# A change to a kernel

A Trainium2 kernel in raw Bass. Each change is traced through the code before it is run; then its result is given, and at the end why.

## The inputs

From the reference program:

~~~python
D_MODEL = 1024
BATCH = 1
SEQ = 512
DEPTH = 2
DEC_BATCH = 8
DEC_SEQ = 8
PAST_LEN = 4096
PAGE_SIZE = 128
POOL_WIDTH = D_MODEL // 2
POOL_WINDOWS = (2, 4, 8, 16)
POOL_GROUPS = len(POOL_WINDOWS)
POOL_GROUP_DIM = POOL_WIDTH // POOL_GROUPS
POOL_BUF = max(POOL_WINDOWS) - 1
RET_WIDTH = D_MODEL - POOL_WIDTH
RET_HEADS = 4
RET_HEAD_DIM = RET_WIDTH // RET_HEADS
RET_CHUNK = 128
ROPE_BASE = 10000.0
IN_WIDTH = POOL_WIDTH + 4 * RET_WIDTH
N_EXPERT_GROUPS = 4
EXPERTS_PER_GROUP = 4
N_EXPERTS = N_EXPERT_GROUPS * EXPERTS_PER_GROUP
EXPERT_TOP_K = 2
D_EXPERT = D_MODEL // 4
RMS_EPS = 1e-6
GN_EPS = 1e-5
kernel_name = "hybrid_pool_retention_hmoe_step"
_drawn_inputs = setup_inputs
def setup_inputs(seed: int = 0) -> dict:
    key = jax.random.key(seed)
    ks = jax.random.split(key, 20)
    f32 = jnp.float32
    nrm = lambda k, s, sc: jax.random.normal(k, s, f32) * sc
    return {
        "x_prompt": nrm(ks[0], (BATCH, SEQ, D_MODEL), 1.0),
        "x_sample": nrm(ks[1], (DEC_BATCH, DEC_SEQ, D_MODEL), 1.0),
        "cache_pool": nrm(ks[2], (DEPTH, DEC_BATCH, POOL_BUF, POOL_WIDTH), 1.0),
        "state_ret": nrm(ks[3], (DEPTH, DEC_BATCH, RET_HEADS, RET_HEAD_DIM, RET_HEAD_DIM), 0.5),
        "norm_mix": 1.0 + nrm(ks[4], (DEPTH, D_MODEL), 0.02),
        "w_in": nrm(ks[5], (DEPTH, D_MODEL, IN_WIDTH), D_MODEL ** -0.5),
        "w_pool": nrm(ks[6], (DEPTH, POOL_GROUPS, POOL_GROUP_DIM, POOL_GROUP_DIM), POOL_GROUP_DIM ** -0.5),
        "pool_scale": 1.0 + nrm(ks[7], (DEPTH, POOL_WIDTH), 0.1),
        "ret_gn": 1.0 + nrm(ks[8], (DEPTH, RET_WIDTH), 0.02),
        "w_out": nrm(ks[9], (DEPTH, D_MODEL, D_MODEL), D_MODEL ** -0.5),
        "norm_ffn": 1.0 + nrm(ks[10], (DEPTH, D_MODEL), 0.02),
        "w_router_group": nrm(ks[11], (DEPTH, D_MODEL, N_EXPERT_GROUPS), D_MODEL ** -0.5),
        "b_router_group": nrm(ks[12], (DEPTH, N_EXPERT_GROUPS), 0.01),
        "w_router_expert": nrm(ks[13], (DEPTH, D_MODEL, N_EXPERTS), D_MODEL ** -0.5),
        "b_router_expert": nrm(ks[14], (DEPTH, N_EXPERTS), 0.01),
        "w_gate": nrm(ks[15], (DEPTH, N_EXPERTS, D_MODEL, D_EXPERT), D_MODEL ** -0.5),
        "w_up": nrm(ks[16], (DEPTH, N_EXPERTS, D_MODEL, D_EXPERT), D_MODEL ** -0.5),
        "w_down": nrm(ks[17], (DEPTH, N_EXPERTS, D_EXPERT, D_MODEL), D_EXPERT ** -0.5),
        "norm_final": 1.0 + nrm(ks[18], (D_MODEL,), 0.02),
    }
def setup_inputs(seed=0):
    import zlib
    import numpy as np
    out = dict(_drawn_inputs(seed))
    spreads = {}
    factors = {'ret_gn': 3.214, 'b_router_group': 2.782, 'b_router_expert': 11.819, 'norm_final': 8.385}
    for name, (base, spread) in spreads.items():
        noise = np.random.default_rng([zlib.crc32(name.encode()), seed]).standard_normal(out[name].shape)
        drawn = base * np.exp(spread * noise) if base else spread * noise
        out[name] = __import__('jax').numpy.asarray(drawn.astype(out[name].dtype))
    for name, factor in factors.items():
        out[name] = (out[name] * factor).astype(out[name].dtype)
    return out
~~~

## The kernel

This version passes the check below. Parts that the changes do not touch are left out, as marked.

~~~python
from contextlib import ExitStack
import numpy as np
import concourse.bass as bass
from concourse import mybir
ALU = mybir.AluOpType
ACT = mybir.ActivationFunctionType
AX = mybir.AxisListType
F32 = mybir.dt.float32
F32R = mybir.dt.float32r
BF16 = mybir.dt.bfloat16
I32 = mybir.dt.int32
U32 = mybir.dt.uint32
P = 128
D = 1024
SEQ, DECB, DECS, PAST = 512, 8, 8, 4096
NL = 2
KC = D // P
NT = 5
LAST = NT - 1
NSAMP = DECB * DECS
# ... lines 21 to 34 left out
ROOT_AT = (8, RAW + NT)
LOOP0, LOOP1 = 5, 14
AHEAD = 3
WOUT = [(1, k) for k in range(4)] + [(0, k) for k in range(8)] + [(1, k) for k in range(4, 8)]
# ... lines 39 to 45 stand in the diff
CST_LOADS = len(CST_AT) + 4
EPS_RMS, EPS_GN = 1e-6, 1e-5
OUT_OF_RANGE = 1000000.0
NO_ROW = 16 * P
def constant_tables():
# ... lines 51 to 59 left out
    scale = f(P) ** f(-0.5)
    def decay(chunk):
# ... lines 62 to 64 left out
        return np.where(same[:, None, :], e, 0).astype(f) * scale
    def row_eps(chunk):
        return EPS_GN * np.exp(-2.0 * ((p % chunk) + 1.0).astype(f)[:, None] * log_g[None])
    def kdecay(chunk):
        return np.exp((chunk - 1.0 - (p % chunk)).astype(f)[:, None] * log_g[None]) * scale
    def kdecay_sample(first):
        late = np.where(np.arange(NH) >= first, f(DECS), f(0))[None]
        return np.exp(((DECS - 1.0 - (p % DECS)).astype(f)[:, None] - late) * log_g[None]) * scale
# ... lines 73 to 75 left out
    seq_mask = (p[:, None] // DECS == np.arange(DECB)[None]) & (p[:, None] < NSAMP)
    valid = np.ones((P, NT), f)
    valid[NSAMP:, LAST] = 0
    parts = {
        "ident": np.eye(P), "inv": np.broadcast_to(invc[None], (P, NH, 16)),
# ... lines 81 to 94 left out
    at, cols, n = {}, [], 0
    for k, a in parts.items():
# ... lines 97 to 99 left out
        cols.append(a)
# ... lines 101 to 104 left out
    return at, np.concatenate(cols, 1).astype(f), tri.astype(f), chunk
def build(nc, a, o):
# ... lines 107 to 110 left out
    ctx = ExitStack()
    with ctx:
# ... lines 113 to 124 left out
        gain = tile("gain", [P, D])
# ... lines 126 to 204 left out
        both = route("both", [P, 2, NT, NE], BF16)
# ... lines 206 to 218 left out
        ss = tile("ss", [P, NT])
        ss2 = tile("ss2", [P, NT])
        ssb = tile("ssb", [P, NT])
        rms = tile("rms", [P, NT])
        rstd = tile("rstd", [P, NT])
# ... lines 224 to 229 left out
        eps = tile("eps", [P, 2])
# ... lines 231 to 234 left out
        s0_end = [tile(f"s0_end{h}", [P, DECB, P], off=s0_at[h]) for h in range(LATE)]
        kv_end = tile("kv_end", [P, 2 * LATE, P], off=region + 32 * 1024)
# ... lines 237 to 240 left out
        xn = [[tile(f"xm{t}", [P, D], off=e0 + 4096 * t) for t in range(NT)],
              [tile(f"xf{t}", [P, D], off=(r12, r12 + 4096, d_at, s0_at[0], s0_at[1])[t]) for t in range(NT)]]
# ... lines 243 to 254 left out
        turnB = tile("turnB", [P, SEQ], off=s0_at[1] + 2048)
        on = [heads_tile(f"on{t}", d_at + 2048 * t if t < LAST else r12 + 10 * 1024) for t in range(NT)]
        vb = [tile(f"vb{i}", [P, DECB, P], off=(d_at, d_at + 4096, gn_at, d_at + 4096)[i]) for i in range(NH)]
        gu3_at, dn3_at = (s0_at[0], d_at), (gn_at, region + 4096 * 8)
        wgu3 = [tile(f"wgu3_{h}", [P, KC // 2, 2 * F], off=gu3_at[h]) for h in range(2)]
# ... lines 260 to 266 stand in the diff
        def sem(name):
            return ctx.enter_context(nc.semaphore(name))
        cst_ld = sem("cst_ld"); row_ld = [sem(f"row_ld{t}") for t in range(NT)]; gain_ld = sem("gain_ld"); gcol_ld = sem("gcol_ld")
        small_ld = sem("small_ld"); raw_ld = [sem(f"raw_ld{i}") for i in range(RAW)]
        s0_ld = [sem(f"s0_ld{h}") for h in range(NH)]; gu_ld = [[sem(f"gu_ld{s}_{h}") for h in range(2)] for s in range(3)]
# ... lines 272 to 278 left out
        ready0 = sem("ready0"); still_set = sem("still_set"); sq_done = sem("sq_done"); rms_done = sem("rms_done"); xn_done = sem("xn_done")
# ... lines 280 to 298 left out
        comb = sem("comb"); gdiag_done = sem("gdiag_done"); sum_mm = sem("sum_mm")
# ... lines 300 to 309 left out
        ident = c("ident")
# ... lines 311 to 317 left out
        def q_turned(h, t):
            return qT[:, h, 0:NSAMP] if t == LAST else z[:, h, OFFS["q"], t * P:(t + 1) * P]
        def keys_there(L, t):
            return (NT + 1) * L + (NT + 1 if t == LAST else t + 1)
        def over(ap, n, dim=1):
            v = ap.unsqueeze(dim)
            shape = list(v.shape)
# ... lines 325 to 328 left out
        HI_LAST, LO_LAST = slice(SEQ, SEQ + NSAMP), slice(SEQ + NSAMP, TOK)
        def hi_cols(t):
            return HI_LAST if t == LAST else slice(t * P, (t + 1) * P)
        def lo_part(hi, lo, t):
            return (hi, LO_LAST) if t == LAST else (lo, slice(t * P, (t + 1) * P))
        def tokens(t):
            return NSAMP if t == LAST else P
# ... lines 336 to 345 left out
        def mix_lo_done(L):
            return 15 * L - 1
        def ffn_hi_done(L):
            return 15 * L + KC
# ... lines 350 to 356 stand in the diff
            return COMBS * (L - 1) + 5
        def early_there(eng, L, t):
            if t == 1:
                eng.wait_ge(gu3_ld[0], 32 * (L + 1))
# ... lines 361 to 415 left out
            return isinstance(e, int) and e == 0
        def second(e):
            return isinstance(e, int) and e == 1
        def final(e):
# ... lines 420 to 426 stand in the diff
        def tr_bank(n, i):
            return ps[(4 if n % 2 else 5) + i % 3][:, :]
        XMM_STEPS = (3, 11, 15)
        def rows_turned(L, e, half):
# ... lines 431 to 433 left out
        def step_done(eng, S):
# ... lines 435 to 441 left out
            else:
                i = s - WIN_STEPS
                if i in XMM_STEPS:
                    eng.wait_ge(xmm, 3 * NT * L + NT * (XMM_STEPS.index(i) + 1))
                else:
                    eng.wait_ge(wpe, 48 * L + 35 + i + 1 - sum(j < i for j in XMM_STEPS))
        block = ctx.enter_context(nc.Block())
        @block.sync
        def _(sp):
            def load_x(t):
                if t < LAST:
                    sp.dma_start(x[:, t, :], a["x_prompt"][0, t * P:(t + 1) * P, :]).then_inc(row_ld[t], 16)
                else:
                    sp.dma_start(x[0:NSAMP, LAST, :], a["x_sample"].rearrange("b s d -> (b s) d")).then_inc(row_ld[LAST], 16)
            def load_gain(n):
                if n:
                    sp.wait_ge(xn_done, 5 * n)
                src = a["norm_final"] if n == NL else a["norm_ffn"][n]
                sp.dma_start(gain[:, :], src.partition_broadcast(P)).then_inc(gain_ld, 16)
# ... lines 461 to 484 left out
            def overflow(L):
# ... lines 486 to 488 left out
                with sp.If(n > P):
# ... lines 490 to 498 left out
                    for t in range(NT):
                        sp.dma_start(back[t][0:tokens(t), :], y_d[t * P:t * P + tokens(t), :]).then_inc(v["ld"], 16)
# ... lines 501 to 514 left out
            def early_rows(L):
# ... lines 516 to 518 left out
                for t in range(NT):
                    sp.dma_start(back[t][0:tokens(t), :], y_d[t * P:t * P + tokens(t), :]).then_inc(gu3_ld[0] if t == 1 else early_ld[min(t, 1)], 16)
            def late_rows(L, t):
                dst = back[LAST][NSAMP:P, :] if t == LAST and L + 1 == NL else term(t, 1)[0:tokens(t), :]
                sp.dma_start(dst, y_d[TOK + t * P:TOK + t * P + tokens(t), :]).then_inc(row_ld[t], 16)
            def store_states(L):
                for h in range(LATE):
                    sp.wait_ge(s_new, LATE * L + h + 1)
                    sp.dma_start(o["new_ret_sample"][L, h], s0_end[h][:, :, :]).then_inc(s0_st, 16)
            def load_cols(k):
                sp.dma_start(x_in[:, k, :], a["x_cols"][k]).then_inc(raw_ld[k % RAW], 16)
            def load_cst(i):
                cols = slice(cst_cuts[i], cst_cuts[i + 1])
                sp.dma_start(cst[:, cols], a["cst"][:, cols]).then_inc(cst_ld if i else small_ld, 16)
# ... lines 533 to 554 left out
            for L in range(NL):
                for s in range(RAW, WIN_STEPS):
# ... lines 557 to 566 left out
                    if s == 20:
# ... lines 568 to 570 left out
                        sp.dma_start(o["new_pool_sample"][L, :, BUF - DECS:BUF, :], unat[0:NSAMP, LAST, :]).then_inc(upool_st, 16)
# ... lines 572 to 578 left out
                sp.dma_start(kv_d[:, 0:LATE, :], kd[0][0:NSAMP, 0:LATE, :]).then_inc(late_st, 16)
                sp.dma_start(kv_d[:, LATE:2 * LATE, :], heads(zq(LAST, "v"))[0:NSAMP, 0:LATE, :]).then_inc(late_st, 16)
# ... lines 581 to 618 left out
                for h in range(LATE):
                    sp.dma_start(s0_end[h][:, :, :], a["state_ret"][L, h]).then_inc(gain_ld, 16)
                sp.dma_start(kv_end[0:NSAMP, :, :], kv_d).then_inc(gain_ld, 16)
# ... lines 622 to 637 left out
            sp.wait_ge(row_ld[FINAL[-1]], 16 + 16 * NL)
# ... lines 639 to 645 left out
        def _(pool):
# ... lines 647 to 651 left out
            pool.memset(eps[:, 0:1], EPS_RMS).then_inc(ready0, 1)
            pool.memset(eps[:, 1:2], EPS_GN).then_inc(ready0, 1)
# ... lines 654 to 676 left out
            def window(L, g):
# ... lines 678 to 681 left out
                for r in range(g + 1):
# ... lines 683 to 685 left out
                    pool.tensor_tensor(dst[:, lo:UW], src[:, lo:UW], src[:, lo - n:UW - n], ALU.add).then_inc(win_done, 1)
# ... lines 687 to 707 left out
            for L in range(NL):
# ... lines 709 to 742 left out
                for half in range(2):
                    cols = slice(512 * half, 512 * half + 512)
                    pool.wait_ge(xw, 15 * L + NT * (1 + half) + NT)
                    if half == 0:
                        pool.wait_ge(sq_done, 16 * L + 2 * NT)
                    else:
                        pool.wait_ge(sq_done, 16 * L + 3 * NT + 1)
                    pool.tensor_tensor(xn[1][LAST][0:NSAMP, cols], x[0:NSAMP, LAST, cols], gain[0:NSAMP, cols], ALU.mult).then_inc(xg_done, 1)
# ... lines 751 to 795 left out
        def o_hi(eng, L, t):
            eng.wait_ge(on_tr, NT * L + t + 1)
            eng.activation(hT[:, NH:KC, hi_cols(t)], heads(ps[B_ON[t % 2]][:, :])[:, :, 0:tokens(t)], ACT.Copy).then_inc(ohi, 1)
        @block.scalar
        def _(sc):
            def table(func):
                i = (ACT.Sqrt, ACT.Exp, ACT.Silu).index(func)
                sc.activation(warm[:, i:i + 1], eps[:, 0:1], func)
            def mix_square(L, t):
                x_there(sc, L, t)
                sc.activation(xn[0][t][:, :], x[:, t, :], ACT.Square, accum_out=ss[:, t:t + 1]).then_inc(sq_done, 1)
            def mix_root(L):
                sc.wait_ge(sq_done, 16 * L + NT)
                sc.activation(rms[:, :], ss[:, :], ACT.Sqrt, bias=eps[:, 0:1], scale=1.0 / D).then_inc(rms_done, 1)
            def mix_hi(L, t, halves=range(2)):
                for half in halves:
                    i = 2 * t + half
                    sc.wait_ge(tr_done, 20 * L - 10 + i + 1)
                    sc.activation(hT[:, 4 * half:4 * half + 4, hi_cols(t)],
                                  tr_bank(0, i).rearrange("p (k c) -> p k c", k=4)[:, :, 0:tokens(t)], ACT.Copy).then_inc(hi_done, 1)
            def ffn_square(L, t, half):
# ... lines 817 to 819 left out
                cols = slice(512 * half, 512 * half + 512)
                sc.activation(xn[1][t][:, cols], x[:, t, cols], ACT.Square, accum_out=(ss, ss2)[half][:, t:t + 1]).then_inc(sq_done, 1)
            def ffn_first_half(L):
                sc.wait_ge(sq_done, 16 * L + 2 * NT)
                sc.activation(ssb[:, :], ss[:, :], ACT.Identity, bias=eps[:, 0:1], scale=1.0 / D).then_inc(sq_done, 1)
            def ffn_root(L, t):
                sc.wait_ge(sq_done, 16 * L + 2 * NT + t + 2)
                sc.activation(rms[:, t:t + 1], ss2[:, t:t + 1], ACT.Sqrt, bias=ssb[:, t:t + 1], scale=1.0 / D).then_inc(rms_done, 1)
# ... lines 828 to 830 left out
            def xn_out(L, t):
                sc.wait_ge(xn_done, NT * L + t + 1)
                n = tokens(t)
                sc.dma_start(xn_d[t * P:t * P + n, :], xn[1][t][0:n, :]).then_inc(xn_st, 16)
            def scaled_rows(L):
                sc.wait_ge(xg_done, 2 * (L + 1))
                sc.wait_ge(rstd_done, 2 * L + 2)
                sc.activation(xn[1][LAST][0:NSAMP, :], xn[1][LAST][0:NSAMP, :], ACT.Copy, scale=rstd[0:NSAMP, LAST:NT]).then_inc(xn_done, 1)
            def late_state(L, h, n):
                sc.wait_ge(skv_mm, 6 * L + LATE_STEPS.index((h, n)) + 1)
                sc.activation(s_out[h - LATE][:, 4 * n:4 * n + 4, :], ps[B_LATE[h - LATE][n]][:, :].rearrange("p (b e) -> p b e", b=4),
                              ACT.Copy, scale=float(chunk_decay[1][h])).then_inc(s_late, 1)
            def gate_diagonals():
                sc.wait_ge(gain_ld, end_loads(NL - 1))
                for j, t in enumerate(BY_PE):
                    for k in range(2):
                        if t == LAST:
                            rows = slice(NSAMP * k, NSAMP * k + NSAMP)
                            sc.activation(gdiag[rows, j, 0, 0:NSAMP], ident[rows, rows], ACT.Copy, scale=gate_end[rows, :]).then_inc(gdiag_done, 1)
                        else:
# ... lines 851 to 871 stand in the diff
                    last = sc.activation(s0_end[h][:, 4 * n:4 * n + 4, :], ps[B_END[h][n]][:, :].rearrange("p (b e) -> p b e", b=4),
                                         ACT.Copy, scale=float(chunk_decay[1][h]))
                last.then_inc(s_new, 1)
            def w_hi(L, s):
                S = W_STEPS * L + s
                raw_there(sc, L, s)
                if S >= SPL:
                    step_done(sc, S - SPL)
                if s < WIN_STEPS:
                    sc.activation(wh[S % SPL][:, :], raw[S % RAW][:, :], ACT.Copy, scale=gcol[:, 0, L, s % KC:s % KC + 1]).then_inc(whi, 1)
                else:
                    sc.activation(wh[S % SPL][:, :], raw[S % RAW][:, :], ACT.Copy).then_inc(whi, 1)
            def z_evac(L, g, tiles):
                for t in tiles:
# ... lines 886 to 891 left out
                    by = 1.0 if g == 1 and t < LAST else rstd[:, t:t + 1]
                    sc.activation(dst, ps[m % ZB][:, :], func, scale=by).then_inc(z_part if t == LAST else zfree[m % ZB], 1)
# ... lines 894 to 918 left out
            def rows_hi(L, e, halves=range(2)):
                for half in halves:
                    ks = slice(4 * half, 4 * half + 4)
                    if first(e) and half == 0:
                        sc.wait_ge(t_mm, rows_turned(L, e, 0) - 1)
                        sc.activation(hgTh[:, 0:2, :], ps[3][:, 0:2 * P].rearrange("p (k c) -> p k c", k=2), ACT.Copy).then_inc(hg_hi, 1)
                        ks = slice(2, 4)
# ... lines 926 to 963 left out
            def pool_u(L, g):
# ... lines 965 to 971 left out
                sc.activation(samp[:, :, 16:24], ps[7][:, 0:NSAMP].rearrange("p (b s) -> p b s", b=DECB), ACT.Copy).then_inc(uT_done, 1)
            def pool_hi(L, g):
                sc.wait_ge(small_ld, 96 * L + 64)
                sc.wait_ge(yp_done, NH * L + g + 1)
                sc.activation(hP[:, g, 0:SEQ], ps[6][:, :], ACT.Copy, scale=pscale[:, g:g + 1]).then_inc(phi, 1)
                sc.activation(hP[:, g, HI_LAST], ps[7][:, 0:NSAMP], ACT.Copy, scale=pscale[:, g:g + 1]).then_inc(phi, 1)
# ... lines 978 to 986 left out
            def key_decay(L, t):
# ... lines 988 to 990 left out
                for h in range(NH):
                    dst = kd_late[:, h - LATE, :] if t == LAST and h >= LATE else kd[t % 2][:, h, :]
                    last = sc.activation(dst, zq(t, "k")[:, h * P:(h + 1) * P], ACT.Copy,
                                         scale=c("kdec", 1 + NL)[:, 1 + L if t == LAST else 0, h:h + 1])
                last.then_inc(kd_done, 1)
            def group_root(L, t):
                sc.wait_ge(gn_st, NT * L + t + 1)
                sc.activation(gnrt[:, :], gnv[:, :], ACT.Sqrt).then_inc(gn_rt, 1)
            def first_hi(k):
                raw_there(sc, 0, k)
                sc.activation(hT[:, k, 0:SEQ + NSAMP], x_in[:, k, :], ACT.Copy).then_inc(hi_done, 1)
            sc.dma_start(raw[0][:, :], a["w_in"][0, 0:P, 0:PW]).then_inc(raw_ld[0], 16)
            sc.wait_ge(ready0, 4)
            for L in range(NL):
# ... lines 1005 to 1085 left out
                sc.activation(name_p[:, :, :], both[:, :, :, :].rearrange("p k t e -> p (k t) e"), ACT.Copy,
                              scale=c("pair", 2 * NT)[:, 0, 0:1]).then_inc(names_p, 1)
# ... lines 1088 to 1104 left out
                with sc.If(n > P):
                    with sc.Fori(1, (NT - 1) * NE + 1) as i:
# ... lines 1107 to 1115 left out
                        sc.activation(y[0][:, 512:D], ps[4][:, :], ACT.Copy).then_inc(v["y"], 1)
# ... lines 1117 to 1129 left out
            def last_store(i):
                t = FINAL[i]
                sc.wait_ge(xn_done, NT * NL + i + 1)
                if t < LAST:
                    sc.dma_start(o["y_prompt"][0, t * P:(t + 1) * P, :], xn[0][t][:, :]).then_inc(xn_st, 16)
                else:
                    sc.dma_start(o["y_sample"].rearrange("b s d -> (b s) d"), xn[0][t][0:NSAMP, :]).then_inc(xn_st, 16)
# ... lines 1137 to 1146 left out
        def pool_mix(pe, L, g):
            pe.wait_ge(d_done, NH * L + g + 1)
            pe.matmul(ps[6][:, :], wpool[:, g, :], dT[:, 0:SEQ], start=True, stop=True)
            pe.matmul(ps[7][:, 0:NSAMP], wpool[:, g, :], dT[:, SEQ:SEQ + NSAMP], start=True, stop=True).then_inc(yp_done, 1)
# ... lines 1151 to 1158 left out
        def _(pe):
# ... lines 1160 to 1181 left out
            def idle_turns(bank, n):
                for _ in range(n):
                    pe.matmul(ps[bank][:, :], still[:, :], over(still[:, :], 4), start=True, stop=True)
# ... lines 1185 to 1257 left out
            def down(L, e, s, k):
# ... lines 1259 to 1265 left out
                for m in range(2):
                    cols = slice(m * 512, (m + 1) * 512)
# ... lines 1268 to 1368 left out
            def qk_t(L, t):
# ... lines 1370 to 1376 left out
                if t == LAST:
                    for h in range(NH):
                        pe.transpose(ps[B_Q][:, h * P:(h + 1) * P], zq(t, "q")[:, h * P:(h + 1) * P], ident)
                for h in range(NH):
                    last = pe.transpose(ps[B_K][:, h * P:(h + 1) * P], zq(t, "k")[:, h * P:(h + 1) * P], ident)
                last.then_inc(qk_tr, 1)
            def scores(L, t):
                pe.wait_ge(qk_ev, keys_there(L, t))
                n = tokens(t)
# ... lines 1386 to 1422 left out
            def late_old(L, h, n):
                pe.matmul(ps[B_LATE[h - LATE][n]][:, :], ident, s0[h][:, 4 * n:4 * n + 4, :], start=True, stop=False)
            def late_new(L, h, n):
                pe.wait_ge(vb_done, NH * L + h - LATE + 1)
                pe.matmul(ps[B_LATE[h - LATE][n]][:, :], kd_late[:, h - LATE, :], vb[h][:, 4 * n:4 * n + 4, :],
                          start=False, stop=True).then_inc(skv_mm, 1)
            def end_state(L, h):
                pe.wait_ge(gain_ld, end_loads(L))
                old = L + 1 < NL
                if old:
                    for n in range(2):
                        pe.matmul(ps[B_END[h][n]][:, :], ident, s0_end[h][:, 4 * n:4 * n + 4, :], start=True, stop=False)
                pe.wait_ge(vb_done, NH * L + NH - LATE + h + 1)
                for n in range(2):
                    last = pe.matmul(ps[B_END[h][n]][:, :], kv_end[0:NSAMP, h, :], vb[h][0:NSAMP, 4 * n:4 * n + 4, :], start=not old, stop=True)
                last.then_inc(skv_mm, 1)
            def back(L):
                pe.wait_ge(o_ev, L + 1)
                for h in range(NH):
                    last = pe.transpose(ps[B_OT][:, h * P:(h + 1) * P], scT[1][:, h, :], ident)
                last.then_inc(o_back, 1)
            def own_rows(t):
                n = tokens(t)
                for half in range(2):
                    pe.matmul(ps[BY_PE[t][half]][0:n, :], ident[0:n, 0:n], x[0:n, t, 512 * half:512 * half + 512], start=True, stop=False)
            def gated_rows(t, k, done):
                n = tokens(t)
                for half in range(2):
                    last = pe.matmul(ps[BY_PE[t][half]][0:n, :], gdiag[:, list(BY_PE).index(t), k, 0:n], term(t, k)[:, 512 * half:512 * half + 512],
                                     start=False, stop=done)
                if done:
                    last.then_inc(sum_mm, 1)
            pe.wait_ge(still_set, 1)
            idle_turns(7, 11)
            for L in range(NL):
                if L:
                    mix_rows(L, 0, (0,))
                    idle_turns(0, 3)
# ... lines 1461 to 1468 left out
                for s in range(EARLY[L], WIN_STEPS):
# ... lines 1470 to 1474 left out
                    if s in U_AT:
                        g = U_AT.index(s)
# ... lines 1477 to 1483 left out
                        for t in range(LAST):
                            pe.transpose(ps[6][:, t * P:(t + 1) * P], unat[:, t, g * P:(g + 1) * P], ident)
                        pe.transpose(ps[7][:, 0:P], unat[:, LAST, g * P:(g + 1) * P], ident).then_inc(ut_done, 1)
                    if s in M_AT:
                        pool_mix(pe, L, M_AT.index(s))
                    if s in T_AT:
                        qk_t(L, T_AT.index(s))
                    if s in S_AT:
                        scores(L, S_AT.index(s))
                    if s in O_AT:
                        outputs(L, O_AT.index(s))
# ... lines 1495 to 1558 left out
                idle_turns(3, 1)
# ... lines 1560 to 1564 left out
                idle_turns(0, 4)
# ... lines 1566 to 1595 left out
                if L + 1 < NL:
                    end_state(L, 0)
                    end_state(L, 1)
                    idle_turns(0, 4)
            end_state(NL - 1, 0)
            own_rows(3)
            end_state(NL - 1, 1)
            own_rows(LAST)
            pe.wait_ge(gdiag_done, 4)
            early_there(pe, NL - 1, 3)
            gated_rows(3, 0, False)
            pe.wait_ge(s_new, LATE * (NL - 1) + 1)
            idle_turns(B_END[0][0], 4)
            pe.wait_ge(row_ld[3], 16 + 16 * NL)
            gated_rows(3, 1, True)
            idle_turns(B_END[0][0], 4)
            early_there(pe, NL - 1, LAST)
            pe.wait_ge(row_ld[LAST], 16 + 16 * NL)
            gated_rows(LAST, 0, True)
        def o_lo(ve, L, t):
            ve.wait_ge(ohi, NT * L + t + 1)
            low, cols = lo_part(hT, lT, t)
            ve.tensor_tensor(low[:, NH:KC, cols], heads(ps[B_ON[t % 2]][:, :])[:, :, 0:tokens(t)], hT[:, NH:KC, hi_cols(t)].bitcast(F32),
                             ALU.subtract).then_inc(olo, 1)
        def x_add(ve, L, n, t):
# ... lines 1621 to 1623 left out
            v = x[0:tokens(t), t, half * 512:(half + 1) * 512]
            if t == LAST:
                ve.tensor_tensor(v, v, ps[B_W[m]][NSAMP:P, :], ALU.add).then_inc(xw_part, 1)
                ve.wait_ge(xw_part, 3 * L + n + 1)
            ve.tensor_tensor(v, v, ps[B_W[m]][0:tokens(t), :], ALU.add).then_inc(xw, 1)
        def routing(ve, L, link, gu_lo, rank_tiles):
# ... lines 1630 to 1634 left out
            link(rank_tiles(L, slice(3, NT)))
# ... lines 1636 to 1641 left out
            link(ve.tensor_tensor(of_two[:, :, EPG:], taken, padded[:, :, EPG - 1:EPG - 1 + NE], ALU.add))
            link(ve.tensor_tensor(of_four[:, :, :], of_two[:, :, EPG:], of_two[:, :, EPG - 2:EPG - 2 + NE], ALU.add))
# ... lines 1644 to 1651 left out
            with nc.allow_low_precision(reason="whole numbers: exact below 256, and none above 127 comes below 128"):
                link(ve.tensor_reduce(place_b[:, :, :].rearrange("p i j -> p (i j)"), by_pick, AX.X, ALU.add))
            for pairs in (slice(0, 3), slice(3, NT)):
# ... lines 1655 to 1658 left out
            link(ve.tensor_reduce(place_of[:, :], by_pick, AX.X, ALU.add))
            ve.wait_ge(tab_mm, L + 1)
            for w in range(2):
                last = ve.tensor_scalar(rowidx[:, w, :].rearrange("p (j g) -> p g j", g=NG), ps[2][:, w * NE:(w + 1) * NE].rearrange("p (g j) -> p g j", g=NG),
                                        float(NO_ROW), None, ALU.add)
# ... lines 1664 to 1666 left out
            link(ve.tensor_reduce(small[:, 1:3, :].rearrange("p k t -> p (k t)"), by_pick, AX.X, ALU.add))
            link(ve.tensor_tensor(col(3), col(1), col(2), ALU.max))
            link(ve.tensor_tensor(small[:, 1:3, :], small[:, 1:3, :], over(col(3), 2), ALU.subtract))
            ve.tensor_tensor(small[:, 4:6, :], small[:, 1:3, :], over(rstd[:, :], 2), ALU.mult)
            ve.tensor_tensor(gds[:, :, :], gd[:, :, :], wide(rstd[:, :], 4), ALU.mult)
            ve.tensor_copy(most[:, :], most_f[:, :]).then_inc(most_done, 1)
            ve.wait_ge(exp_out, 2 * L + 2)
            ve.tensor_reduce(col(8), gex[:, :, :], AX.X, ALU.add)
            link(ve.tensor_tensor(col(9), col(6), col(7), ALU.add))
# ... lines 1676 to 1712 left out
        def _(ve):
# ... lines 1714 to 1718 left out
            def mix_lo(L, t, halves=range(2)):
                for half in halves:
                    i = 2 * t + half
                    ve.wait_ge(hi_done, mix_hi_done(L) + i + 1)
                    ks = slice(4 * half, 4 * half + 4)
                    low, cols = lo_part(hT, lT, t)
                    ve.tensor_tensor(low[:, ks, cols], tr_bank(0, i).rearrange("p (k c) -> p k c", k=4)[:, :, 0:tokens(t)],
# ... lines 1726 to 1734 left out
            def mix_scale(L):
                ve.wait_ge(rms_done, 6 * L + 1)
                ve.tensor_tensor(msq[:, 0:LAST], rms[:, 0:LAST], rms[:, 0:LAST], ALU.mult)
                ve.reciprocal(rstd[:, :], rms[:, :]).then_inc(rstd_done, 1)
# ... lines 1739 to 1742 left out
            def ffn_scale(L, t):
                ve.wait_ge(rms_done, 6 * L + 2 + t)
                last = ve.reciprocal(rstd[:, t:t + 1], rms[:, t:t + 1])
# ... lines 1746 to 1750 left out
            def xn_rows(L, t):
                if t == 0:
                    ve.wait_ge(gain_ld, 64 * L + 16)
                ve.scalar_tensor_tensor(out=xn[1][t][:, :], in0=x[:, t, :], scalar=rstd[:, t:t + 1], in1=gain[:, :],
                                        op0=ALU.mult, op1=ALU.mult).then_inc(xn_done, 1)
            def bias_scale(L, tiles):
                n = tiles.stop - tiles.start
                return ve.tensor_tensor(brms[:, tiles, :], over(rbias[:, :], n), rms[:, tiles].unsqueeze(2).to_broadcast([P, n, 20]), ALU.mult)
            def rank_tiles(L, tiles):
                n = tiles.stop - tiles.start
                ve.wait_ge(lg_mm, 3 * L + (1 if tiles.stop < NT else 2))
                if tiles.stop < NT:
                    last = ve.tensor_tensor(lg[:, tiles, :], ps[0][:, 0:20 * n].rearrange("p (t n) -> p t n", n=20), brms[:, tiles, :], ALU.add)
                else:
                    ve.tensor_tensor(lg[:, 3, :], ps[1][:, 0:20], brms[:, 3, :], ALU.add)
                    ve.wait_ge(lg_mm, 3 * L + 3)
                    last = ve.tensor_tensor(lg[0:NSAMP, LAST, :], ps[7][0:NSAMP, 0:20], brms[0:NSAMP, LAST, :], ALU.add)
                link(last)
                by_four = lg[:, tiles, :].rearrange("p t (r a) -> p (t r) a", a=4)
                rows = slice(5 * tiles.start, 5 * tiles.stop)
# ... lines 1771 to 1773 left out
                return ve.tensor_reduce(rank[:, tiles, :].rearrange("p t (r a) -> p (t r) a", a=4), duel[:, rows, :, :], AX.X, ALU.add)
            def last_norm():
                ve.wait_ge(gain_ld, 64 * (NL - 1) + 32)
                by_ve = [t for t in FINAL if t not in BY_PE]
# ... lines 1778 to 1797 stand in the diff
                if s < WIN_STEPS:
                    ve.scalar_tensor_tensor(out=wl[S % SPL][:, :], in0=raw[S % RAW][:, :], scalar=gcol[:, 0, L, s % KC:s % KC + 1],
                                            in1=wh[S % SPL][:, :].bitcast(F32), op0=ALU.mult, op1=ALU.subtract).then_inc(wlo, 1)
                else:
                    ve.tensor_tensor(wl[S % SPL][:, :], raw[S % RAW][:, :], wh[S % SPL][:, :].bitcast(F32), ALU.subtract).then_inc(wlo, 1)
# ... lines 1803 to 1810 left out
            def rows_lo(L, e):
                for half in range(2):
                    ks = slice(4 * half, 4 * half + 4)
                    if first(e) and half == 0:
# ... lines 1815 to 1817 left out
                        ks = slice(2, 4)
# ... lines 1819 to 1821 left out
            def y_evac(L, e, s, n):
# ... lines 1823 to 1827 left out
                ve.tensor_copy(y[s][:, 512:D], y_bank(e, 1)).then_inc(yV, 1)
# ... lines 1829 to 1856 left out
            ve.memset(x[NSAMP:P, LAST, :], 0.0).then_inc(ready0, 1)
            def z_evac(L, g, tiles):
                for t in tiles:
# ... lines 1860 to 1864 left out
                    else:
                        ve.tensor_scalar(dst, ps[m % ZB][:, :], rstd[:, t:t + 1], None, ALU.mult).then_inc(zfree[m % ZB], 1)
            def z_last(L, g):
# ... lines 1868 to 1870 left out
                ve.scalar_tensor_tensor(out=dst, in0=ps[m % ZB][NSAMP:P, :], scalar=rstd[0:NSAMP, LAST:NT], in1=dst,
                                        op0=ALU.mult, op1=ALU.add).then_inc(zfree[m % ZB] if g < 4 else z_sum, 1)
# ... lines 1873 to 1886 left out
            def pool_lo(L, g):
# ... lines 1888 to 1891 left out
                ve.scalar_tensor_tensor(out=hP[:, g, LO_LAST], in0=ps[7][:, 0:NSAMP], scalar=pscale[:, g:g + 1], in1=hP[:, g, HI_LAST].bitcast(F32),
                                        op0=ALU.mult, op1=ALU.subtract).then_inc(plo, 1)
            def first_term(L, t):
                n = tokens(t)
                return ve.scalar_tensor_tensor(out=back[t][0:n, :], in0=back[t][0:n, :], scalar=pgate[0:n, 0, t:t + 1], in1=x[0:n, t, :],
                                               op0=ALU.mult, op1=ALU.add)
# ... lines 1898 to 1900 left out
            def late_sum(L, t, first_done, cols=slice(0, D)):
                n = tokens(t)
                ve.wait_ge(row_ld[t], 16 + 16 * (L + 1))
                ve.wait_ge(comb, COMBS * L + first_done)
                ve.scalar_tensor_tensor(out=x[0:n, t, cols], in0=term(t, 1)[0:n, cols], scalar=pgate[0:n, 1, t:t + 1], in1=back[t][0:n, cols],
                                        op0=ALU.mult, op1=ALU.add).then_inc(comb, 1)
# ... lines 1907 to 1912 left out
            def group_stats(L, t):
# ... lines 1914 to 1923 left out
                ve.scalar_tensor_tensor(out=gnv[:, :], in0=c("gneps", 2)[:, int(t == LAST), :], scalar=msq[:, t:t + 1], in1=mv[:, :, 1],
                                        op0=ALU.mult, op1=ALU.add).then_inc(gn_st, 1)
            def state(L, t):
# ... lines 1927 to 1929 left out
                for h in range(NH):
                    if t == 0:
                        last = ve.tensor_copy(st[:, h, :], ps[B_KV][:, h * P:(h + 1) * P])
                    else:
                        last = ve.scalar_tensor_tensor(out=st[:, h, :], in0=st[:, h, :], scalar=float(chunk_decay[0][h]),
                                                       in1=ps[B_KV][:, h * P:(h + 1) * P], op0=ALU.mult, op1=ALU.add)
# ... lines 1936 to 1947 left out
                ve.wait_ge(sg_done, T + 1)
                ve.tensor_tensor(on[t][:, :, :], on[t][:, :, :], heads(zq(t, "g")), ALU.mult).then_inc(on_done, 1)
            def sample_state(L, h):
                ve.wait_ge(skv_mm, 6 * L + 4 + h + 1)
                for n in range(2):
                    v = s0_end[h][:, 4 * n:4 * n + 4, :]
                    last = ve.scalar_tensor_tensor(out=v, in0=v, scalar=float(chunk_decay[1][h]),
                                                   in1=ps[B_END[h][n]][:, :].rearrange("p (b e) -> p b e", b=4), op0=ALU.mult, op1=ALU.add)
                last.then_inc(s_new, 1)
            ve.wait_ge(ready0, 4)
            for L in range(NL):
                if L:
                    ve.wait_ge(names_b, 2 * L)
                    early_sum(L - 1, 2)
                    for s in range(RAW):
                        w_lo(L, s)
                    early_sum(L - 1, 3)
                    for half in range(2):
                        late_sum(L - 1, 0, 1, slice(512 * half, 512 * half + 512))
# ... lines 1967 to 1978 left out
                else:
                    ve.wait_ge(gcol_ld, 16)
                    raw_there(ve, 0, 0)
                    ve.tensor_copy(hT[:, 0, 0:SEQ + NSAMP], x_in[:, 0, :]).then_inc(hi_done, 1)
# ... lines 1983 to 1987 left out
                for s in range(RAW, WIN_STEPS + 4):
# ... lines 1989 to 1995 left out
                    if s - 2 in M_AT:
                        if L == 0 and s - 2 == M_AT[0]:
                            ve.wait_ge(small_ld, 64)
                        pool_d(L, M_AT.index(s - 2))
                    if s - 3 in M_AT:
                        pool_lo(L, M_AT.index(s - 3))
# ... lines 2002 to 2004 left out
                    if s - 3 in S_AT:
                        score_decay(L, S_AT.index(s - 3))
                    if s < WIN_STEPS + 2 and s - 3 in O_AT:
                        group_stats(L, O_AT.index(s - 3))
                        state(L, O_AT.index(s - 3))
                    if s - 4 in O_AT[0:2]:
                        group_norm(L, O_AT.index(s - 4))
# ... lines 2012 to 2130 left out
~~~

## The check

Each version is built for the chip and then run in the instruction-level simulator with its race detector on. The run must end, and the outputs must be finite and agree with the reference within bounds. A version can fail by a data race, a semaphore race, a deadlock, NaN or inf, wrong values, a read of memory that it has not written, or a refusal by the build. The simulator fills memory that was never written with NaN and refuses most reads of bytes that still belong to an earlier tile. The race detector takes semaphore waits and drains, with what follows from them, as order. Queue order serves between TensorE's matmuls and transposes, except in the row-tile case below; on another engine it does not order a compute instruction's write after an earlier compute instruction's read, whatever the distance. It also counts as data races, when nothing orders them, two engines on one PSUM bank and 32-partition quadrant, reads included; two matmuls from different row tiles of one tiling mode into one bank and quadrant; and two Pool instructions in which different Q7 cores both read or both write the same 16 partitions, the cores being counted from each operand's start partition. A wait on an engine's compute instruction covers its earlier compute instructions. Most reads of SBUF or PSUM bytes last written under another tensor's name are refused, padding included.

## Change 1, to the kernel above

~~~diff
--- before.py
+++ after.py
@@ -39,7 +39,7 @@
 U_AT, M_AT = (9, 13, 17, 21), (12, 16, 20, 26)
 T_AT, S_AT, O_AT = (30, 32, 34, 37), (31, 33, 35, 38), (33, 36, 39)
 FINAL = (0, 1, 3, 2, LAST)
-BY_PE = {3: (5, 0), LAST: (6, 7)}
+BY_PE = {3: (0, 1), LAST: (6, 7)}
 LATE = 2
 COMBS = 2 * NT + 1
 CST_AT = (11, 12, 13)
@@ -260,7 +260,8 @@
         gul3 = [tile(f"gul3_{h}", [P, KC // 2, 2 * F], F32R, off=gu3_at[h]) for h in range(2)]
         wdn3 = [tile(f"wdn3_{k}", [P, D], off=dn3_at[k]) for k in range(2)]
         dnl3 = [tile(f"dnl3_{k}", [P, D], F32R, off=dn3_at[k]) for k in range(2)]
-        ps = [ctx.enter_context(nc.psum_tensor(f"ps{i}", [P, 512], F32)) for i in range(8)]
+        twin = [ctx.enter_context(nc.psum_tensor(f"ps{i}", [P, 2, 512], F32)) for i in range(4)]
+        ps = [twin[i // 2][:, i % 2, :] for i in range(8)]
         xn_d = nc.dram_tensor("xn_d", (SEQ + NSAMP, D), F32).ap()
         y_d = nc.dram_tensor("y_d", (2 * TOK, D), F32).ap()
         kv_d = nc.dram_tensor("kv_d", (NSAMP, 2 * LATE, P), F32).ap()
@@ -350,7 +351,9 @@
         def ffn_lo_done(L):
             return 15 * L + KC + 1
         def squares(i):
-            return 16 * NL + sum(3 if t in BY_PE else 1 for t in FINAL[:i]) + (2 if FINAL[i] in BY_PE else 1)
+            return 16 * NL + i + 1
+        def summed(t):
+            return twin[BY_PE[t][0] // 2][0:tokens(t), :, :].rearrange("p a b -> p (a b)")
         def comb_at(t):
             return COMBS * (NL - 1) + 4 + [u for u in FINAL if u not in BY_PE].index(t)
         def first_half_at(L):
@@ -420,7 +423,7 @@
             return isinstance(e, int) and e == NE - 1
         B_Q, B_K, B_SC, B_O, B_KV = 6, 7, 6, 1, 7
         B_OT, B_ON = 0, (4, 5)
-        B_END = ((3, 4), (1, 2))
+        B_END = ((3, 4), (5, 2))
         LATE_STEPS = ((2, 0), (3, 0), (3, 1), (2, 1))
         B_LATE = ((4, 5), (6, 7))
         B_W = (2, 3, 2, 3, 2, 6, 7, 3, 2, 1, 0, 7, 3, 1, 2)
@@ -851,21 +854,15 @@
                             sc.activation(gdiag[:, j, k, :], ident, ACT.Copy, scale=pgate[:, k, t:t + 1]).then_inc(gdiag_done, 1)
             def last_root(i):
                 t = FINAL[i]
+                n = tokens(t)
                 if t in BY_PE:
-                    n, j = tokens(t), list(BY_PE).index(t)
-                    sc.wait_ge(sum_mm, j + 1)
-                    for half in range(2):
-                        sc.activation(xn[0][t][0:n, 512 * half:512 * half + 512], ps[BY_PE[t][half]][0:n, :], ACT.Square,
-                                      accum_out=(ss, ss2)[half][0:n, t:t + 1]).then_inc(sq_done, 1)
-                    sc.wait_ge(sq_done, squares(i) - 1)
-                    sc.activation(ssb[0:n, t:t + 1], ss[0:n, t:t + 1], ACT.Identity, bias=eps[0:n, 0:1], scale=1.0 / D).then_inc(sq_done, 1)
-                    sc.wait_ge(sq_done, squares(i) + 1)
-                    sc.activation(rms[0:n, t:t + 1], ss2[0:n, t:t + 1], ACT.Sqrt, bias=ssb[0:n, t:t + 1], scale=1.0 / D).then_inc(rms_done, 1)
+                    sc.wait_ge(sum_mm, list(BY_PE).index(t) + 1)
+                    sc.activation(xn[0][t][0:n, :], summed(t), ACT.Square, accum_out=ss[0:n, t:t + 1]).then_inc(sq_done, 1)
                 else:
                     sc.wait_ge(comb, comb_at(t))
                     sc.activation(xn[0][t][:, :], x[:, t, :], ACT.Square, accum_out=ss[:, t:t + 1]).then_inc(sq_done, 1)
-                    sc.wait_ge(sq_done, squares(i))
-                    sc.activation(rms[:, t:t + 1], ss[:, t:t + 1], ACT.Sqrt, bias=eps[:, 0:1], scale=1.0 / D).then_inc(rms_done, 1)
+                sc.wait_ge(sq_done, squares(i))
+                sc.activation(rms[0:n, t:t + 1], ss[0:n, t:t + 1], ACT.Sqrt, bias=eps[0:n, 0:1], scale=1.0 / D).then_inc(rms_done, 1)
             def end_state(L, h):
                 sc.wait_ge(skv_mm, 6 * L + 4 + h + 1)
                 for n in range(2):
@@ -1778,20 +1775,13 @@
                 late_sum(NL - 1, by_ve[0], 1)
                 late_sum(NL - 1, by_ve[1], 2)
                 for i, t in enumerate(FINAL):
-                    if i == 2:
+                    if i == 1:
                         late_sum(NL - 1, by_ve[2], 3)
                     n = tokens(t)
                     ve.wait_ge(rms_done, 6 * NL + i + 1)
                     link(ve.reciprocal(rstd[0:n, t:t + 1], rms[0:n, t:t + 1]))
-                    if t in BY_PE:
-                        for half in range(2):
-                            cols = slice(512 * half, 512 * half + 512)
-                            last = ve.scalar_tensor_tensor(out=xn[0][t][0:n, cols], in0=ps[BY_PE[t][half]][0:n, :], scalar=rstd[0:n, t:t + 1],
-                                                           in1=gain[0:n, cols], op0=ALU.mult, op1=ALU.mult)
-                    else:
-                        last = ve.scalar_tensor_tensor(out=xn[0][t][:, :], in0=x[:, t, :], scalar=rstd[:, t:t + 1], in1=gain[:, :],
-                                                       op0=ALU.mult, op1=ALU.mult)
-                    last.then_inc(xn_done, 1)
+                    ve.scalar_tensor_tensor(out=xn[0][t][0:n, :], in0=summed(t) if t in BY_PE else x[:, t, :], scalar=rstd[0:n, t:t + 1],
+                                            in1=gain[0:n, :], op0=ALU.mult, op1=ALU.mult).then_inc(xn_done, 1)
             def w_lo(L, s):
                 S = W_STEPS * L + s
                 ve.wait_ge(whi, S + 1)
~~~

### Trace

1. Hunks in order.
 - `BY_PE[3]` goes from banks (5, 0) to (0, 1); `LAST` keeps (6, 7).
 - Eight one-bank PSUM tensors become four `twin` tensors `[P, 2, 512]`; `ps[i]` becomes a view of one half.
 - `squares(i)` becomes `16 * NL + i + 1`; `summed(t)` is a flat two-bank view.
 - `B_END[1]` goes from (1, 2) to (5, 2).
 - `last_root` does one Square of 1024 columns for a PE row, and one Sqrt with `eps` for all rows; `ss2` and `ssb` leave the tail.
 - `last_norm` moves `late_sum(..., by_ve[2], 3)` from i == 2 to i == 1, and makes one 1024-wide multiply per row.

2. Space and views. A twin is 2 * 512 * 4 = 4096 bytes, two banks. Four make 16 KiB, the whole of PSUM, as eight of 2048 did. `twin[i // 2][:, i % 2, :]` maps i = 0 to the first half of twin 0, i = 1 to its second half, and i = 7 to the second half of twin 3. Each bank keeps its own 512 columns, and a matmul through `ps[i][:, :]` stays within one bank. Further slices and rearranges on `ps[i]`, such as `ps[7][0:NSAMP, 0:20]`, act on a 2-D view. The names are consistent because both `ps` and `summed` go through the same twin.

3. Does `summed` name the right banks? For t = 3, `0 // 2 = 0`, so it takes twin 0 (banks 0, 1), rows 0:128. For LAST, `6 // 2 = 3`, so twin 3 (banks 6, 7), rows 0:64. `own_rows` and `gated_rows` write half 0 to `BY_PE[t][0]` and half 1 to `BY_PE[t][1]`, so the flat order matches columns 0..1023. The halves are adjacent, so `p (a b)` is one contiguous run.

4. Legality of a two-bank read by ScalarE and VectorE. The Trainium skill's Advanced Engine Details page states that trn2 can read multiple PSUM banks with a single instruction. The limit of one bank concerns a matmul output. In the new `scalar_tensor_tensor`, in0 is the only tensor from PSUM; `gain` and `rstd` lie in SBUF, and every operand starts at partition 0. The output is SBUF float32.

5. Semaphore counts. Squares, first halves and roots of a layer give `sq_done` 5 + 5 + 1 + 5 = 16, which agrees with `16 * L` in the other waits. In the tail each row now increments once. Row i = 0 waits for 33, i = 2 for 35, i = 4 for 37, each after its own Square. The old three increments and their two inner waits go together, and no printed line of another engine waits on those. `rms_done` stays one per row: 6 * 2 + i + 1 in `last_norm`. `xn_done` stays one per row, so `NT * NL + i + 1` in `last_store` holds.

6. Values of the norm. Before, row 3 used Sqrt(ss2/D + ss/D + eps) in two pieces. Now one accumulator covers 1024 columns and the bias is `eps[0:n, 0:1]`, written by Pool before `ready0`. For LAST, only rows 0:64 of `ss`, `rms` and `rstd` are written and read. No unwritten byte enters.

7. Do the tail's rewrites lack order? Square writes `xn[0][t]`; the VectorE multiply writes the same bytes after `rms_done`, whose Sqrt follows a wait on that Square. `ss[:, t]` was last read by `ffn_first_half` of layer 1, and `ffn_root` waits for that read's increment (`2 * NT + t + 2`); the routing and the sums come after it. This closes.

8. Does moving `late_sum` of row 2 to i == 1 make a cycle? It needs `row_ld[2]` at 48 and `comb` at 11 + 3. `comb_at(0) = 11 + 4` shows that three first terms precede the first late sum, so the second wait is already met. At i == 1 VectorE then waits on `late_rows(1, 2)`. What SP waits for before that load is in lines 622 to 637, left out; no printed line makes it depend on `xn_done` of row 1. ScalarE's wait for `comb_at(2) = 11 + 6` is met earlier than before. No cycle shows.

9. Bank 1 in the last layer. PE issues `end_state(1, 0)` on banks 3 and 4, then `own_rows(3)` on banks 0 and 1. Formerly bank 1 was written by `end_state(1, 1)`, after a `vb_done` wait one higher. Is bank 1 free one wait sooner? In layer 0 the old `end_state(0, 1)` had `old` true and started bank 1 before its own `vb_done` wait, so after the h = 0 wait only. The new write stands at that same point. The last bank-1 reader's release lies in left-out lines, but that parallel supports its being earlier. After `sum_mm`, nothing printed writes banks 0 or 1: the idle turns use `B_END[0][0]` = 3, after the `s_new` wait.

10. Bank 5 in the last layer. `end_state(1, 1)` writes it after `own_rows(3)`, slightly later than `own_rows(3)` formerly did. ScalarE reads it after `skv_mm`, and no later printed line writes it. This closes.

11. Bank 5 in layer 0. PE issues `end_state(0, 1)` into banks 5 and 2, `idle_turns(0, 4)`, then at L = 1 `mix_rows(1, 0, (0,))`. `tr_bank(0, 0)` is `ps[5]`, so the first transposes of layer 1 can land in bank 5. VectorE reads that bank in `sample_state(0, 1)`. Is the read over by then? The transpose needs row 0 of x, which VectorE finishes in `late_sum(0, 0, 1, ...)`; `first_half_at(1)` is 11 * 0 + 5 on `comb`. If `sample_state` precedes that late sum in VectorE's stream, the `comb` wait covers the read. The printed start of VectorE's L = 1 pass holds `early_sum`, `w_lo`, `early_sum`, `late_sum`, with no `sample_state` before the late sums; the call is in a left-out span, either at the end of layer 0 or after the late sums. The waits within `mix_rows` are left out too. The first place closes it, the second leaves a conflict unless a wait that covers the read stands there.

12. Weighing. Shapes, counts, values and operand rules close on printed lines. The riskiest new access is the bank 5 transpose at the start of layer 1, covered by the `comb` wait if VectorE's state update comes earlier; no printed line shows the reverse. A pass is the forecast, with a PSUM race on bank 5 as the main alternative.

Verdict before the run: it passes the check (chance of passing: 57 in 100).

### Result

The version failed with a data race.

~~~text
PsumBankConflict: PSUM bank conflict (core 0): PE WRITE(ps2) and the earlier Activation READ(ps2) both use PSUM bank 5, partitions 0-31, and nothing orders them: the earlier instruction is Activation instruction #384 and engine PE is only synchronized with Activation instructions through #381.
Prior Instruction I-2525 : ACT Activation wait:S[skv_mm]>=6 out=[dt.float32@s0_end1_183_set:[[1024, 128], [1, 512]]] in=[dt.float32@ps2_set+512:[[1024, 128], [1, 512]], 0, 0.8816264867782593, 0] func=ActivationFunctionType.Copy 
Current Instruction I-5710 :  PE Matmult wait:S[comb]>=5 out=[dt.float32@ps2_set+512:[[1024, 128], [1, 128]]] in=[dt.float32@cst_49_set:[[3384, 128], [1, 128]], dt.float32@x_51_set:[[5120, 128], [1, 128]]] start_tensor_calc=True stop_tensor_calc=True is_transpose=True tile_size=(128, 128) tile_position=(0, 0) 
~~~

## Trying a fix

Step 11 named this bank 5 conflict, but the reader is ScalarE's `end_state(0, 1)`, Activation #384 (`skv_mm` 6), against PE's first `mix_rows(1, 0, (0,))` transpose. `comb` 5 orders PE only through Activation #381. `B_END[1]` = (5, 2) exposed it. PE must wait for `s_new` 2, ScalarE's two completions.

~~~diff
--- before.py
+++ after.py
@@ -1454,4 +1454,5 @@
             for L in range(NL):
                 if L:
+                    pe.wait_ge(s_new, LATE * L)
                     mix_rows(L, 0, (0,))
                     idle_turns(0, 3)
~~~

At L = 1 the wait needs both layer 0 increments, and the second covers both reads of banks 5 and 2. ScalarE reached #384 before this transpose in the run, so its increment should not depend on PE passing the wait. Layer 1 increments follow later `skv_mm` work, so the count stays ordered. The remaining risk is a hidden conflict in the last layer, where `own_rows(3)` takes bank 1 earlier. A pass is likely. Chance of passing: 80 in 100.

The patched version passed the check.

The pass confirms that `s_new` >= 2 orders the layer 1 transposes after both ScalarE copies and makes no cycle; the patched version was not run on a chip. It cures the fault and keeps the whole change. The first transposes can no longer overlap the end of layer 0's state copies. The bank 5 copy alone would suffice, but `s_new` reaches 2 only after the bank 2 copy; the narrower order would need a separate semaphore on the first copy, since other waits count `s_new` as one per head.

## Why change 1 failed

The check's rule decides: two engines on one PSUM bank and quadrant, reads included, need an order. Before the change, layer 0 used banks 1 and 2 for this state, which that transpose does not touch.

A chip would be exposed too (not run): the Trainium skill's PSUM page says a collision is not arbitrated and colliding reads return wrong data. An early transpose could also overwrite state bound for `new_ret_sample`.

The trace in hindsight. Step 11 found the right place but chose the wrong reader: "VectorE reads that bank in `sample_state(0, 1)`". That let a `comb` wait seem able to close it.

The printed arithmetic excludes VectorE in layer 0. PE has already added `s0_end` into PSUM there, and `sample_state` would add it again, whereas ScalarE's `end_state` only scales with `ACT.Copy`. A VectorE increment on `comb` does not by itself cover a ScalarE read.

Step 10 has the same exchange reversed: in the last layer `old` is false, so the reader of bank 5 is likely VectorE's `sample_state`. Its closing still stands: no printed later line writes that bank, and the patched version passed. Step 12 repeats the error by resting the pass on VectorE's update. Step 5 names the wrong parts of a right total: the 16 on `sq_done` are fifteen squares and one `ffn_first_half`, while the roots increment `rms_done`.

To carry over. When a change moves a per-layer PSUM result to another bank, settle from the arithmetic which engine evacuates it in each layer, then check that the bank's next writer, in the next layer too, waits on something that covers that engine's read.
